# Token-blocked DRAM layout for the normalised FFN input, with matching loads, operand splits and precombined sums, and a DMA-accumulated residual in the value block

A Trainium2 kernel in Tile, reviewed for correctness before it was run.

## The reference

~~~python
import jax, jax.numpy as jnp
from jax import lax
import numpy as np
D_MODEL = 1024
BATCH = 1
SEQ = 2048
DEPTH = 1
CHUNK = 64
D_MIX = D_MODEL
SWA_HEAD_DIM = 64
SWA_HEADS = (D_MIX // 2) // SWA_HEAD_DIM
SWA_KV_HEADS = 2
SWA_WIDTH = SWA_HEADS * SWA_HEAD_DIM
SWA_KV_WIDTH = SWA_KV_HEADS * SWA_HEAD_DIM
WINDOW = 128
WINDOW_CHUNKS = WINDOW // CHUNK
HGRN_HEAD_DIM = 128
HGRN_WIDTH = D_MIX - SWA_WIDTH
HGRN_HEADS = HGRN_WIDTH // HGRN_HEAD_DIM
IN_SIZES = (SWA_WIDTH, SWA_KV_WIDTH, SWA_KV_WIDTH,
            HGRN_WIDTH, HGRN_WIDTH, HGRN_WIDTH, HGRN_WIDTH)
D_IN = sum(IN_SIZES)
IN_SPLITS = [int(v) for v in np.cumsum(IN_SIZES)[:-1]]
MEM_LEN = 256
XATTN_HEADS = 4
XATTN_HEAD_DIM = D_MODEL // XATTN_HEADS
D_FF = ((8 * D_MODEL // 3 + 255) // 256) * 256
RMS_EPS = 1e-6
NEG_INF = -1e30
kernel_name = "hymba_swa_sink_hgrn2_xattn_layer"
def rms_norm(x, g):
    xf = x.astype(jnp.float32)
    y = xf * lax.rsqrt(jnp.mean(xf * xf, axis=-1, keepdims=True) + RMS_EPS)
    return (y * g.astype(jnp.float32)).astype(x.dtype)
def swa_with_sinks(q, k, v, sinks):
    B, T, Hq, Dh = q.shape
    Hkv = k.shape[2]
    G = Hq // Hkv
    NC = T // CHUNK
    WC = WINDOW_CHUNKS
    L = (WC + 1) * CHUNK
    qc = q.reshape(B, NC, CHUNK, Hkv, G, Dh)
    pad = ((0, 0), (WC * CHUNK, 0), (0, 0), (0, 0))
    kc = jnp.pad(k, pad).reshape(B, NC + WC, CHUNK, Hkv, Dh)
    vc = jnp.pad(v, pad).reshape(B, NC + WC, CHUNK, Hkv, Dh)
    kband = jnp.concatenate([kc[:, j:j + NC] for j in range(WC + 1)], axis=2)
    vband = jnp.concatenate([vc[:, j:j + NC] for j in range(WC + 1)], axis=2)
    band_chunk = jnp.arange(NC)[:, None] - WC + jnp.arange(WC + 1)[None, :]
    valid = jnp.repeat(band_chunk >= 0, CHUNK, axis=1)
    s = jnp.einsum('bnqhgd,bnkhd->bnhgqk', qc, kband).astype(jnp.float32) * (Dh ** -0.5)
    s = jnp.where(valid[None, :, None, None, None, :], s, NEG_INF)
    sink = jnp.broadcast_to(sinks.astype(jnp.float32).reshape(1, 1, Hkv, G, 1, 1),
                            (B, NC, Hkv, G, CHUNK, 1))
    p = jax.nn.softmax(jnp.concatenate([s, sink], axis=-1), axis=-1)[..., :L]
    o = jnp.einsum('bnhgqk,bnkhd->bnqhgd', p.astype(v.dtype), vband)
    return o.reshape(B, T, Hq * Dh)
def hgrn2(q, f_logit, i, g, lb, onorm_g):
    B, T, H, Dk = q.shape
    Dv = i.shape[-1]
    NC = T // CHUNK
    f32 = jnp.float32
    qf = jax.nn.silu(q.astype(f32)) * (Dk ** -0.5)
    lbf = lb.astype(f32)
    f = lbf + (1.0 - lbf) * jax.nn.sigmoid(f_logit.astype(f32))
    kf = 1.0 - f
    logf = jnp.log(f)
    def chunks(a):
        return a.reshape(B, NC, CHUNK, H, a.shape[-1]).transpose(0, 3, 1, 2, 4)
    qc, kc, vc, lc = chunks(qf), chunks(kf), chunks(i.astype(f32)), chunks(logf)
    b = jnp.cumsum(lc, axis=3)
    b_mid = b[:, :, :, CHUNK // 2 - 1:CHUNK // 2]
    b_last = b[:, :, :, CHUNK - 1:CHUNK]
    A = jnp.einsum('bhnqd,bhnkd->bhnqk', qc * jnp.exp(b - b_mid), kc * jnp.exp(b_mid - b))
    causal = jnp.tril(jnp.ones((CHUNK, CHUNK), dtype=bool))
    A = jnp.where(causal, A, 0.0)
    o_intra = jnp.einsum('bhnqk,bhnkv->bhnqv', A, vc)
    kv = jnp.einsum('bhnkd,bhnkv->bhndv', kc * jnp.exp(b_last - b), vc)
    decay = jnp.exp(b_last[:, :, :, 0, :])
    def step(S, inp):
        d, u = inp
        return d[..., None] * S + u, S
    S0 = jnp.zeros((B, H, Dk, Dv), f32)
    _, S_prev = lax.scan(step, S0, (jnp.moveaxis(decay, 2, 0), jnp.moveaxis(kv, 2, 0)))
    S_prev = jnp.moveaxis(S_prev, 0, 2)
    o_inter = jnp.einsum('bhnqd,bhndv->bhnqv', qc * jnp.exp(b), S_prev)
    o = (o_intra + o_inter).transpose(0, 2, 3, 1, 4).reshape(B, T, H, Dv)
    o = rms_norm(o, onorm_g) * jax.nn.silu(g.astype(f32))
    return o.reshape(B, T, H * Dv).astype(q.dtype)
def cross_attention(u, m, wq, wk, wv, wo):
    B, T, _ = u.shape
    M = m.shape[1]
    q = (u @ wq).reshape(B, T, XATTN_HEADS, XATTN_HEAD_DIM)
    k = (m @ wk).reshape(B, M, XATTN_HEADS, XATTN_HEAD_DIM)
    v = (m @ wv).reshape(B, M, XATTN_HEADS, XATTN_HEAD_DIM)
    s = jnp.einsum('bthd,bmhd->bhtm', q, k).astype(jnp.float32) * (XATTN_HEAD_DIM ** -0.5)
    p = jax.nn.softmax(s, axis=-1).astype(v.dtype)
    o = jnp.einsum('bhtm,bmhd->bthd', p, v).reshape(B, T, D_MODEL)
    return o @ wo
def setup_inputs(seed: int = 0) -> dict:
    key = jax.random.key(seed)
    ks = jax.random.split(key, 24)
    f32 = jnp.float32
    def nrm(k, shape, scale):
        return jax.random.normal(k, shape, f32) * scale
    def gain(k, shape):
        return 1.0 + 0.05 * jax.random.normal(k, shape, f32)
    return {
        "x": nrm(ks[0], (BATCH, SEQ, D_MODEL), 1.0),
        "mem": nrm(ks[1], (BATCH, MEM_LEN, D_MODEL), 1.0),
        "w_in": nrm(ks[2], (DEPTH, D_MODEL, D_IN), D_MODEL ** -0.5),
        "sinks": nrm(ks[3], (DEPTH, SWA_HEADS), 0.5),
        "hgrn_lb": nrm(ks[4], (DEPTH + 1, HGRN_WIDTH), 0.1),
        "hgrn_onorm": gain(ks[5], (DEPTH, HGRN_HEAD_DIM)),
        "w_out": nrm(ks[6], (DEPTH, D_MIX, D_MODEL), D_MIX ** -0.5),
        "g_mix_pre": gain(ks[7], (DEPTH, D_MODEL)),
        "g_mix_post": gain(ks[8], (DEPTH, D_MODEL)),
        "g_mem": gain(ks[9], (DEPTH, D_MODEL)),
        "g_x_pre": gain(ks[10], (DEPTH, D_MODEL)),
        "g_x_post": gain(ks[11], (DEPTH, D_MODEL)),
        "wq_x": nrm(ks[12], (DEPTH, D_MODEL, D_MODEL), D_MODEL ** -0.5),
        "wk_x": nrm(ks[13], (DEPTH, D_MODEL, D_MODEL), D_MODEL ** -0.5),
        "wv_x": nrm(ks[14], (DEPTH, D_MODEL, D_MODEL), D_MODEL ** -0.5),
        "wo_x": nrm(ks[15], (DEPTH, D_MODEL, D_MODEL), D_MODEL ** -0.5),
        "g_ffn_pre": gain(ks[16], (DEPTH, D_MODEL)),
        "g_ffn_post": gain(ks[17], (DEPTH, D_MODEL)),
        "w_gate": nrm(ks[18], (DEPTH, D_MODEL, D_FF), D_MODEL ** -0.5),
        "w_up": nrm(ks[19], (DEPTH, D_MODEL, D_FF), D_MODEL ** -0.5),
        "w_down": nrm(ks[20], (DEPTH, D_FF, D_MODEL), D_FF ** -0.5),
    }
def reference(x, mem, w_in, sinks, hgrn_lb, hgrn_onorm, w_out, g_mix_pre, g_mix_post,
              g_mem, g_x_pre, g_x_post, wq_x, wk_x, wv_x, wo_x, g_ffn_pre, g_ffn_post,
              w_gate, w_up, w_down):
    B, T, _ = x.shape
    lb_all = jnp.cumsum(jax.nn.softmax(hgrn_lb.astype(jnp.float32), axis=0), axis=0)
    h = x
    for l in range(DEPTH):
        u = rms_norm(h, g_mix_pre[l])
        z = u @ w_in[l]
        qa, ka, va, qh, fh, ih, gh = jnp.split(z, IN_SPLITS, axis=-1)
        ya = swa_with_sinks(qa.reshape(B, T, SWA_HEADS, SWA_HEAD_DIM),
                            ka.reshape(B, T, SWA_KV_HEADS, SWA_HEAD_DIM),
                            va.reshape(B, T, SWA_KV_HEADS, SWA_HEAD_DIM),
                            sinks[l])
        hv = HGRN_WIDTH // HGRN_HEADS
        yh = hgrn2(qh.reshape(B, T, HGRN_HEADS, HGRN_HEAD_DIM),
                   fh.reshape(B, T, HGRN_HEADS, HGRN_HEAD_DIM),
                   ih.reshape(B, T, HGRN_HEADS, hv),
                   gh.reshape(B, T, HGRN_HEADS, hv),
                   lb_all[l].reshape(HGRN_HEADS, HGRN_HEAD_DIM),
                   hgrn_onorm[l])
        y = jnp.concatenate([ya, yh.astype(ya.dtype)], axis=-1) @ w_out[l]
        h = h + rms_norm(y, g_mix_post[l])
        u = rms_norm(h, g_x_pre[l])
        m = rms_norm(mem, g_mem[l])
        y = cross_attention(u, m, wq_x[l], wk_x[l], wv_x[l], wo_x[l])
        h = h + rms_norm(y, g_x_post[l])
        u = rms_norm(h, g_ffn_pre[l])
        y = (jax.nn.silu(u @ w_gate[l]) * (u @ w_up[l])) @ w_down[l]
        h = h + rms_norm(y, g_ffn_post[l])
    return h
_drawn_inputs = setup_inputs
def setup_inputs(seed=0):
    import zlib
    import numpy as np
    out = dict(_drawn_inputs(seed))
    spreads = {}
    factors = {'sinks': 8.0, 'hgrn_lb': 5.468}
    for name, (base, spread) in spreads.items():
        noise = np.random.default_rng([zlib.crc32(name.encode()), seed]).standard_normal(out[name].shape)
        drawn = base * np.exp(spread * noise) if base else spread * noise
        out[name] = __import__('jax').numpy.asarray(drawn.astype(out[name].dtype))
    for name, factor in factors.items():
        out[name] = (out[name] * factor).astype(out[name].dtype)
    return out
~~~

## The kernel before

This version passed the check below.

Parts that the change does not touch are left out, as marked.

~~~python
import contextlib
import itertools
import numpy as np
import concourse.bacc as _bacc
import concourse.bass as bass
import concourse.tile as tile
from concourse import bass_utils, mybir
from concourse.masks import make_identity
F32 = mybir.dt.float32
F32R = mybir.dt.float32r
I32 = mybir.dt.int32
AF = mybir.ActivationFunctionType
ALU = mybir.AluOpType
AX = mybir.AxisListType
P = 128
T = 2048
D = 1024
M = 256
DIN = 2816
DFF = 2816
KT = D // P
NFF = DFF // P
NB = 2
TB = T // NB
NPB = TB // P
NT = T // P
EPS = 1e-6
BIG = 1e30
C_KA, C_VA, C_QH, C_FH, C_IH, C_GH = 512, 640, 768, 1280, 1792, 2304
def f32(ap):
    return ap.bitcast(F32)
def tc_pool(tc, name):
    return tc.tile_pool(name=name, bufs=2, space=bass.MemoryType.PSUM, reuse_waits="tile")
FOUR = {k: (k, 2) for k in "gtsh"}
MOST = dict(g=("m", 6), t=("m", 6), s=("s", 2), h=("s", 2))
class Layer:
# ... lines 37 to 41 left out
    def small(self, role, w=1):
        self._n += 1
        return self.sm.tile([P, w], F32, tag=role, name=f"{role}_{self._n}")
    def io_tile(self, tag):
        self._n += 1
        return self.io.tile([P, D], F32, tag=tag, name=f"{tag}_{self._n}", bufs=3 if tag == "x" else 2)
# ... lines 48 to 50 left out
    def bank(self, kind):
        self._n += 1
        tag, bufs = self.kinds[kind]
        return self.psum.tile([P, 512], F32, tag=tag, name=f"ps{tag}_{self._n}", bufs=bufs)
    def load(self, dst, src):
        self.nc.sync.dma_start(dst, src)
    def store(self, dst, src):
        self.nc.sync.dma_start(dst, src)
    def gain_tile(self):
        self._n += 1
        return self.gp.tile([P, D], F32, tag="g", name=f"g_{self._n}")
    def extra_tile(self):
        self._n += 1
        return self.st_pool.tile([P, D], F32, tag="extra", name=f"extra_{self._n}", bufs=1)
# ... lines 65 to 101 left out
    def raw_tile(self):
        self._n += 1
        return self.wp.tile([P, D], F32, tag="raw", name=f"raw_{self._n}", bufs=3)
    def split_tiles(self):
        self._n += 1
        hi = self.wp.tile([P, D], F32R, tag="hi", name=f"whi_{self._n}", bufs=2)
        lo = self.wp.tile([P, D], F32R, tag="lo", name=f"wlo_{self._n}", bufs=2)
        return hi, lo
    def split(self, raw, hi, lo, engine="P"):
        self.split2(raw, hi, lo, engine)
    def wcols(self, w, c0, engine="P"):
        raw = self.raw_tile()
        self.load(raw.rearrange("p (k c) -> p k c", k=KT), w[:, c0:c0 + P].rearrange("(k p) c -> p k c", p=P))
        hi, lo = self.split_tiles()
        self.split(raw, hi, lo, engine)
        return (hi.rearrange("p (k c) -> p k c", k=KT), lo.rearrange("p (k c) -> p k c", k=KT))
    def mm3(self, ps, pairs):
        nc = self.nc
        n = len(pairs)
        for i, ((ah, al), (bh, bl)) in enumerate(pairs):
            nc.tensor.matmul(ps, ah, bh, start=(i == 0), stop=False)
            nc.tensor.matmul(ps, ah, bl, start=False, stop=False)
            nc.tensor.matmul(ps, al, bh, start=False, stop=(i == n - 1))
    def run(self):
# ... lines 126 to 128 left out
        kw = dict(reuse_waits="tile")
        self.z_d = tc.dram_tile([DIN, T], F32, name="z_d")
        self.y_d = tc.dram_tile([NT, P, D], F32, name="y_d")
        self.un_d = tc.dram_tile([NPB, 2, P, 512], F32, name="un_d")
        self.h1t_d = tc.dram_tile([NT, 2, P, 512], F32, name="h1t_d")
        self.pt_d = tc.dram_tile([NT, 2, P, 512], F32, name="pt_d")
        self.h1_d = tc.dram_tile([T, D], F32, name="h1_d")
        self.h2_d = tc.dram_tile([T, D], F32, name="h2_d")
        self.qk_d = tc.dram_tile([D, D], F32, name="qk_d")
        self.vo_d = tc.dram_tile([D, D], F32, name="vo_d")
        self.u_d = tc.dram_tile([KT, P, T], F32, name="u_d")
        self.h_d = tc.dram_tile([NFF, P, T], F32, name="hid_d")
        self.y2_d = tc.dram_tile([T, D], F32, name="y2_d")
        with (
            tc.tile_pool(name="cst", bufs=1) as self.cst,
            tc.tile_pool(name="sm", bufs=3, **kw) as self.sm,
            tc.tile_pool(name="edge", bufs=1, side="right") as edge,
        ):
            self.consts()
            for pool in (self.cst, edge):
                nc.gpsimd.memset(pool.tile([P, 24], F32, name="pad"), 0.0)
            with (
                tc.tile_pool(name="gp", bufs=1, **kw) as self.gp,
                tc.tile_pool(name="big", bufs=4, **kw) as self.big,
            ):
                self.mix()
    def mix(self):
        tc, I = self.tc, self.I
        kw = dict(reuse_waits="tile")
        with contextlib.ExitStack() as left:
            def pool(name, at, **k):
                return at.enter_context(tc.tile_pool(name=name, bufs=1, **k, **kw))
            self.mc = pool("mc", left)
            self.r_x = self.cst.tile([P, NT], F32, name="r_x")
            with (
                tc.tile_pool(name="t1", bufs=3, **kw) as self.ts,
                tc.tile_pool(name="t2", bufs=3, **kw) as self.tb,
                tc.tile_pool(name="s1", bufs=2, side="right", **kw) as self.st_pool,
# ... lines 167 to 175 left out
            with tc.tile_pool(name="sw", bufs=1, side="right", **kw) as self.sw:
# ... lines 177 to 198 left out
            with tc.tile_pool(name="xp", bufs=1, side="right", **kw) as self.xp:
# ... lines 200 to 221 left out
            with (
                tc.tile_pool(name="t3", bufs=3, **kw) as self.ts,
                tc.tile_pool(name="t4", bufs=3, **kw) as self.tb,
                tc.tile_pool(name="s3", bufs=2, side="right", **kw) as self.st_pool,
# ... lines 226 to 233 left out
    def consts(self):
        nc = self.nc
        self.ident = self.cst.tile([P, P], F32, name="ident")
        make_identity(nc, self.ident)
        self.mhalf = self.cst.tile([P, 8], F32, name="mhalf")
        nc.vector.memset(self.mhalf, -0.5)
    def fold_cross(self):
        nc, ph = self.nc, self.xp
        gx = ph.tile([P, KT], F32, name="gx")
# ... lines 243 to 245 left out
        mT = [ph.tile([P, KT, M], F32R, name=f"mT{i}") for i in range(2)]
        raw_tile = self.raw_tile
        turn = itertools.count()
        def split_tiles():
# ... lines 250 to 252 left out
            return [ph.tile([P, D], F32R, tag=f"w{x}", name=f"w{x}_{self._n}") for x in ("hi", "lo")]
# ... lines 254 to 259 left out
        def projected(w):
            dst = [ph.tile([P, KT, M], F32R, tag=f"kv{i}", name=f"kv{i}_{self._n}") for i in range(2)]
# ... lines 262 to 322 left out
    def mix_consts(self):
        nc, ph = self.nc, self.mc
        I = self.I
        lb = ph.tile([P, 2, 4], F32, name="lb")
# ... lines 327 to 331 left out
        self.fa = ph.tile([P, 4], F32, name="fa")
        self.fb = ph.tile([P, 4], F32, name="fb")
        nc.vector.tensor_scalar(self.fa, t, 0.25, 0.75, ALU.mult, ALU.add)
        nc.vector.tensor_scalar(self.fb, t, -0.25, 0.25, ALU.mult, ALU.add)
        self.sink = ph.tile([P, 8], F32, name="sink")
        self.load(self.sink, I["sinks"][0:1, :].broadcast_to([P, 8]))
        self.nsink = ph.tile([P, 8], F32, name="nsink")
        nc.vector.tensor_scalar_mul(self.nsink, self.sink, -1.0)
        on = ph.tile([P, 1], F32, name="on_raw")
        self.load(on, I["hgrn_onorm"].rearrange("r p -> p r"))
        self.onorm = ph.tile([P, 1], F32, name="onorm")
        nc.vector.tensor_scalar_mul(self.onorm, on, 0.5)
        self.reset = ph.tile([P, 8, 64], F32, name="reset")
        nc.vector.memset(self.reset, 1.0)
        nc.vector.memset(self.reset[:, :, 0:1], 0.0)
        self.dl = ph.tile([P, 4, T // 64 + 1], F32, name="dl")
        nc.vector.memset(self.dl[:, :, 0:1], 0.0)
        self.G = ph.tile([P, NT, 4, 2], F32, name="G")
        self.G1 = ph.tile([P, NT, 4], F32, name="G1")
    def zero_tiles(self):
        nc, ph = self.nc, self.hg
        self.wmask = self.sw.tile([P, M], F32, name="wmask")
# ... lines 354 to 356 left out
        cm = self.io.tile([P, P], F32, tag="u", name="cm", bufs=2)
# ... lines 358 to 360 left out
        self.cmask = ph.tile([P, P], I32, name="cmask")
        nc.vector.tensor_copy(self.cmask, cm)
        self.atz = []
        for i in range(2):
            a = ph.tile([P, 4, P], F32, name=f"atz{i}")
# ... lines 366 to 368 left out
        self.W = ph.tile([P, 4, P], F32, tag="W", name="W0", bufs=2)
        nc.gpsimd.memset(self.W, 0.0)
    ORDER = [(4, 5), (0, 1), (2, 3)] + [(10 + h, 6 + h) for h in range(4)] + [(c, c + 1) for c in range(14, 22, 2)]
    def pair_tile(self):
        self._n += 1
        return self.st_pool.tile([P, 2, D], F32, tag="pair", name=f"pair_{self._n}", bufs=5)
# ... lines 375 to 393 left out
    def in_first(self):
        nc, I = self.nc, self.I
        stage = []
        def x_loads(s, tiles):
            if tiles[0] == 0:
                stage.append(self.tb.tile([P, 4, D], F32, tag="T", name=f"x0_{s}", bufs=3))
# ... lines 400 to 432 left out
        def later(i, *at):
# ... lines 434 to 436 left out
            for q in range(2):
                self.split2(raw[q, 1][:, :, i * P:(i + 1) * P], *parts(1, i, q), "P")
        for s in range(2):
            for q in range(2):
                self._n += 1
                raw[q, s] = self.pair_tile().rearrange("p a d -> p (a d)").rearrange("p (k t) -> p k t", k=4)
        for q in range(2):
            for s in range(2):
                T[key[q, s]] = self.big.tile([P, 2, 4, 512], F32R, tag="big", name=f"u0_{q}{s}")
        second = {}
        def fetch():
            for s in range(2):
                for q in range(2):
# ... lines 450 to 453 left out
                    yield
        beside = [(), (0,), (1, 2), (3,), (4,), (5,), (6,), (7,), (), (), (), ()]
        get = fetch()
        tokens = [[] for _ in range(len(self.ORDER) + 1)]
        blocks = [("s",) + self.in_block(*p, tokens[i], tokens[i + 1], beside[i + 1], get if i > 9 else (), i < 2,
                                         None if i else lambda: x_loads(0, (2, 3)))
                  for i, p in enumerate(self.ORDER)]
        plain = [b[1:4] + ([],) for b in blocks[:2]]
        blocks[:2] = ([(k, stream, out, lambda: iter(()), keep) for k, (stream, out, _, keep) in zip("qu", plain)]
                      + [("v", lambda kind: iter([None]), out, after, keep) for _, out, after, keep in plain])
        phases = self.phases([(lambda i, j, a, n: raw[i, j][:, a:a + n, :], 4, blocks, None, {})], T)
        PE, ACT, DVE, POOL = (getattr(mybir.EngineType, e) for e in ("PE", "Activation", "DVE", "Pool"))
        next(phases)
        self.turns("h", 36)
        x_loads(1, (0, 1))
        scaled(0, 0)
        b0 = first(0, "sh")
# ... lines 471 to 474 left out
        with self.queued(self.traced(POOL), self.traced(DVE)):
            next(phases)
        b1 = first(1, "gt")
        a1, v1 = self.traced(ACT), self.traced(DVE)
        next(phases)
        next(phases)
        x_loads(1, (2, 3))
        scaled(0, 2, a0, v1)
# ... lines 483 to 487 left out
        with self.queued(self.traced(PE)):
            next(phases)
        b3 = first(3, "sh")
        a3, v3 = self.traced(ACT), self.traced(DVE)
        with self.queued(self.traced(PE)):
            next(phases)
        with self.queued(a3):
            for i, b in ((1, b1), (2, b2), (3, b3)):
# ... lines 496 to 513 left out
        for s in range(2):
            u.append([])
            for q in range(2):
                self._n += 1
                t = self.big.tile([P, 2, 4, 512], F32R, tag="big", name=f"u1_{q}{s}")
# ... lines 519 to 528 left out
        S = list(stream)
# ... lines 530 to 539 left out
    def in_block(self, ca, cb, x, ahead, beside, get, plain, between):
# ... lines 541 to 552 left out
        def out(i, j, a, b):
            c0 = (ca, cb)[i] * P
            if plain:
                self._n += 1
                t = self.st_pool.tile([P, 512], F32, tag="part", name=f"zp_{self._n}", bufs=3)
# ... lines 558 to 573 left out
            else:
                self._n += 1
                t = self.st_pool.tile([P, 512], F32, tag="part", name=f"th_{self._n}", bufs=3)
# ... lines 577 to 640 left out
    def decays(self, b, h, f, e1, e2):
        nc = self.nc
        NCB = TB // 64
# ... lines 644 to 668 left out
    def swa_front(self, n, kinds):
# ... lines 670 to 675 left out
        for g in range(2):
            qd = ph.tile([P, 4, P], F32, tag="qd", name=f"qd{n}_{g}", bufs=2)
# ... lines 678 to 680 left out
            q = ph.tile([P, 4, P], F32R, tag="qs", name=f"qs{n}_{g}", bufs=2)
# ... lines 682 to 684 left out
        kr = ph.tile([P, 2, M], F32, tag="kr", name=f"kr{n}")
        kl = ph.tile([P, 2, M], F32R, tag="kl", name=f"kl{n}")
        kh = ph.tile([P, 2, M], F32R, tag="kh", name=f"kh{n}")
# ... lines 688 to 692 left out
        vr = ph.tile([P, P], F32, tag="vr", name=f"vr{n}")
# ... lines 694 to 696 left out
        vst = ph.tile([P, 2, P], F32R, tag="vst", name=f"vst{n}", bufs=3)
# ... lines 698 to 703 left out
        S = []
        for g in range(2):
            mn = self.small("w_mn", 4)
            den = self.small("w_den", 4)
            for i2 in range(2):
                s = ph.tile([P, 2, M], F32, tag="S", name=f"S{n}_{g}{i2}", bufs=6)
# ... lines 710 to 735 left out
    def swa_back(self, n, kinds, S, vs):
# ... lines 737 to 740 left out
        ys = ph.tile([P, 4, P], F32, tag="ys", name=f"ys{n}")
        for g in range(2):
            t = []
            for kb in range(nk):
# ... lines 745 to 748 left out
                th = ph.tile([P, 512], F32R, tag="pth", name=f"pth{n}_{g}{kb}", bufs=3)
                tl = ph.tile([P, 512], F32R, tag="ptl", name=f"ptl{n}_{g}{kb}", bufs=2)
# ... lines 751 to 762 left out
    def hgrn_front(self, n, kinds):
# ... lines 764 to 766 left out
        kinds = itertools.cycle(kinds)
        def get(t, c):
            self.load(t, z[c:c + 512, t0:t0 + P].rearrange("(h p) t -> p h t", p=P))
            return t
        def new(tag, bufs=1, w=P):
            return ph.tile([P, 4, w], F32, tag=tag, name=f"{tag}{n}", bufs=bufs)
# ... lines 773 to 803 left out
    def hgrn_state(self, n, kinds, kt, vt):
        nc, ph = self.nc, self.hg
        prev = self.W
        W = self.W = ph.tile([P, 4, P], F32, tag="W", name=f"W{n}", bufs=2)
# ... lines 808 to 812 left out
    def hgrn_out(self, n, kinds, q6, at, vt, W):
        nc, ph = self.nc, self.hg
        sg = ph.tile([P, 4, P], F32, tag="sg", name=f"sg{n}")
# ... lines 816 to 822 left out
        on = ph.tile([P, 4, P], F32, tag="on", name=f"on{n}")
# ... lines 824 to 832 left out
    def hgrn_last(self, n, kinds, on, sg):
# ... lines 834 to 837 left out
        nc.vector.scalar_tensor_tensor(sg, ps.rearrange("p (h t) -> p h t", h=4), self.onorm[:, 0:1], sg,
                                       ALU.mult, ALU.mult)
        self.store(self.y_d[n, :, 512:1024], sg.rearrange("p k t -> p (k t)"))
    def hgrn(self, pairs, kinds):
        f, o = {}, {}
        for n in itertools.chain(pairs, (None, None)):
# ... lines 844 to 846 left out
            if f:
                m, (q6, at, kt, vt) = f.popitem()
                o[m] = self.hgrn_out(m, kinds, q6, at, vt, self.W)
                self.hgrn_state(m, kinds, kt, vt)
            if n is not None:
                f[n] = self.hgrn_front(n, kinds)
            yield
    def swa(self, pairs, kinds):
        last = None
        for n in itertools.chain(pairs, (None,)):
            cur = None if n is None else (n, kinds(n)) + self.swa_front(n, kinds(n))
            if last is not None:
                self.swa_back(*last)
            last = cur
            yield
    STEPS = {"s": (1, 5, 6, 3, 7, 2, 4), "p": (1, 2, 8, 3), "q": (1, 2), "u": (1, 2), "v": (8, 3)}
    TAKES = {"s": (1,) * 7, "p": (2, 2, 0, 0), "q": (4, 0), "u": (2, 2), "v": (0, 0)}
    BLOCK = {1: (0, 0), 8: (0, 1), 2: (1, 0), 3: (1, 1)}
    def split2(self, raw, hi, lo, engine):
        if engine == "A":
            self.nc.scalar.activation(hi, raw, AF.Copy)
        else:
            self.nc.gpsimd.tensor_scalar(hi, raw, 1.0, 1.0, ALU.mult, ALU.mult)
        self.nc.vector.tensor_tensor(lo, raw, f32(hi), ALU.subtract)
    CHAIN = (5, 7, 6, 4)
    def resident(self, get, nk, key, dst, keep, sums):
        nc = self.nc
        halves = [(0, (nk + 1) // 2), ((nk + 1) // 2, nk)]
        def fetched(a, b):
            if key in self.BLOCK:
                return get(*self.BLOCK[key], a, b - a), None
            if sums:
                return get(key, None, a, b - a), None
            if key == 5:
                return get(0, 1, a, b - a), get(0, 0, a, b - a)
            if key == 7:
                return get(1, 1, a, b - a), get(0, 1, a, b - a)
            if key == 6:
                return keep[7][len(src)], get(0, 0, a, b - a)
            return get(1, 0, a, b - a), keep[6][len(src)]
        def split(a, b, t, o):
            if o is not None:
                nc.vector.tensor_tensor(t, t, o, ALU.add if key == 6 else ALU.subtract)
            self.split2(t, dst[:, 0, a:b], dst[:, 1, a:b], "A")
        src = []
        for a, b in halves:
            t, o = fetched(a, b)
            src.append(t)
            if key in (6, 7):
                keep[key] = src
            yield lambda a=a, b=b, t=t, o=o: split(a, b, t, o)
    def combined(self, get, nk, dst):
        nc = self.nc
        halves = [(0, (nk + 1) // 2), ((nk + 1) // 2, nk)]
        for a, b in halves:
            def put(key, t, o, op):
                with self.behind():
                    nc.vector.tensor_tensor(t, t, o, op)
                self.store(dst[self.CHAIN.index(key), :, a * 512:b * 512], t.rearrange("p k d -> p (k d)"))
            for x, y, key in (((0, 1), (0, 0), 5), ((1, 1), (0, 1), 7), (None, (0, 0), 6), (None, (1, 0), 4)):
                if x:
                    t = get(0, *x, a, b - a)
                o = get(1, *y, a, b - a)
                for _ in range(3):
                    yield
                if key == 4:
                    put(4, o, t, ALU.subtract)
                else:
                    put(key, t, o, ALU.add if key == 6 else ALU.subtract)
                yield
    @contextlib.contextmanager
    def behind(self):
        with contextlib.ExitStack() as at:
            for e in (mybir.EngineType.Activation, mybir.EngineType.DVE):
                if self.last.get(e) is not None:
                    at.enter_context(self.tc.issue_after(self.last[e]))
            yield
# ... lines 924 to 928 left out
    def streamed(self, load, nk, kind, engine=None, tiles=False, blocked=False):
# ... lines 930 to 934 left out
        for j in range(2):
            self._n += 1
            t = self.ts.tile([P, 4, 256], F32, tag="raw", name=f"sraw_{self._n}", bufs=self.raws)
# ... lines 938 to 949 left out
        if kind == "u":
            t = self.tb.tile([P, 4, 2, 4, P], F32R, tag="T", name="S_u", bufs=3)
            room += [t[:, i] for i in range(4)]
        def made(src, e):
            self._n += 1
            t = room.pop(0) if room else self.ts.tile([P, 2, 4, P], F32R, tag="S", name=f"S_{self._n}", bufs=5)
# ... lines 956 to 958 left out
        def combine(a, b, op):
            self._n += 1
            t = self.st_pool.tile([P, 4, P], F32, tag="sum", name=f"sum_{self._n}", bufs=3)[:, :nk, :]
# ... lines 962 to 988 left out
    def seven(self, S, T, nk, out, addend):
# ... lines 990 to 993 left out
        def copy(ps, i, j):
            self._n += 1
            t = self.st_pool.tile([P, 512], F32, tag="part", name=f"part_{self._n}", bufs=3)
# ... lines 997 to 1024 left out
    def eight(self, S, T, nk, out):
        for kind in "uv":
            keep = keep if kind == "v" else []
            yield from self.plain(S, T, nk, out, keep, kind)
    def plain(self, S, T, nk, out, keep, kind):
        x, y = self.bank("g"), self.bank("t")
        if kind == "q":
# ... lines 1032 to 1064 left out
    def phases(self, jobs, first, prologue=None):
# ... lines 1066 to 1079 left out
        if first:
            for i, p in enumerate(first):
# ... lines 1082 to 1085 left out
                slots[i] = ("A", uses[k][-1], i)
        def fetch(n, tile):
            def get(i, j, a, c):
                t = tile().rearrange("p (k d) -> p k d", d=512)[:, :c]
                if j is None:
                    self.load(t.rearrange("p k d -> p (k d)"), jobs[n][3][self.CHAIN.index(i), :, a * 512:(a + c) * 512])
                else:
                    jobs[n][0](t, i, j, a, c)
                return t
            return jobs[n][0] if first else get
        def lag(k):
            return 2 if k[1] in self.BLOCK or jobs[k[0]][3] is not None else 0
        def split(g):
            if pending and pending[0][0] <= g:
                _, k, f = pending.pop(0)
                f()
                left[k] -= 1
                return True
            return False
        def half(g, tile):
            if current[0] is None:
                if not queue:
                    return False
                free = min(slots, key=lambda s: s[1])
                if free[1] > g:
                    return False
                n, p, _ = k = queue.pop(0)
                slots.remove(free)
                slots.append((free[0], uses[k][-1], free[2]))
                self._n += 1
                dst = (self.big if free[0] == "A" else self.tb).tile(
                    [P, 2, 4, 512], F32R, tag="big" if free[0] == "A" else "T", name=f"T_{self._n}",
                    bufs=4 if free[0] == "A" else 3)[:, :, :jobs[n][1]]
                T[k] = dst
                left[k] = 2
                current[:] = [(k, self.resident(fetch(n, tile), jobs[n][1], p, dst, keep[n], jobs[n][3] is not None)), 0]
            k, f = current[0]
            pending.append((g + lag(k), k, next(f)))
            current[1] += 1
            if current[1] == 2:
                next(f, None)
                current[0] = None
            return True
        class Ready(dict):
            def __getitem__(_, p):
                q = next(q for q in range(g, len(steps)) if steps[q][2] == p)
                n, i, _ = steps[q]
                key = (n, p, i > len(jobs[n][2]) // 2 if p == 8 else 0)
                while left.get(key, 1):
                    if not split(len(steps)):
                        assert half(g - 1, self.row_tile), (g, key, queue[:3], slots)
                return T[key]
        blocks = [b for job in jobs for b in job[2]]
        streams, ready, made = [], [], [0]
        def stream(at):
            if at < len(blocks):
                streams.append(blocks[at][1](blocks[at][0]))
                next(streams[-1])
        def upto(count):
            while made[0] < count:
                s = next(streams[0], None)
                if s is None:
                    streams.pop(0)
                    continue
                ready.append(s)
                made[0] += 1
        if not first:
# ... lines 1153 to 1162 left out
            yield
        after = []
        g = 0
        at = 0
        self.last = {}
        fresh = False
        for _, nk, bl, _, beside in jobs:
            for i, (kind, _, out, follow, addend) in enumerate(bl):
                stream(at + 1)
                after += [f() for f in beside.get(i, ())]
                run = (self.seven(ready, Ready(), nk, out, addend) if kind == "s" else
                       self.eight(ready, Ready(), nk, out) if kind == "p" else
                       self.plain(ready, Ready(), nk, out, addend, kind))
                change = kind == "s" and i == len(bl) - 1
                for q in range(len(self.STEPS[kind])):
                    for _ in range(1 if g or not first else 3):
# ... lines 1179 to 1185 left out
                    for _ in range(1 if kind == "s" else 2):
                        for f in list(after):
                            if next(f, after) is after:
                                after.remove(f)
                        if pending and lag(pending[0][1]):
# ... lines 1191 to 1194 left out
                        if not first or g > 1:
                            half(g, self.row_tile)
                    if change or kind == "s" and fresh:
                        split(g)
                        if change and q in (0, 3, 6):
                            half(g, self.row_tile)
                    g += 1
                after.append(follow())
# ... lines 1203 to 1207 left out
    def transposed(self, y, t):
# ... lines 1209 to 1216 left out
        return tv
    def blocked(self, y, t):
        for h in range(2):
            hs = slice(h * 512, (h + 1) * 512)
            self.nc.vector.transpose(t[:, hs].rearrange("p (b k j) -> p b k j", b=4, k=4),
                                     y[:, hs].rearrange("p (k b i) -> p b k i", b=4, k=4))
        return t
    def store_blocked(self, dst, t):
        for a in range(4):
            self.store(dst[:, :, a * P:(a + 1) * P].rearrange("h (b i) s -> i (h b) s", b=4),
                       t[a * 32:(a + 1) * 32, :].rearrange("i (g s) -> i g s", g=8))
    def store_transposed(self, dst, n, tv):
        self.store(dst[:, :, n * P:(n + 1) * P].rearrange("k p t -> p k t"), tv)
    def w_out(self, t, i, j, k0, n):
        for s in range(1 if i else 2):
            d = t if i else t[64 * s:64 * s + 64]
            r = 512 + k0 * P if i else 256 * s + 64 * k0
            p = P if i else 64
            self.load(d, self.I["w_out"][r:r + p * n, j * 512:(j + 1) * 512].rearrange("(k p) d -> p k d", p=p))
    def sums(self, name, src, nk, *tiles):
        dst = self.tc.dram_tile([4, P, nk * 512], F32, name=name)
        def get(which, i, j, k0, n):
            t = tiles[which]().rearrange("p (k d) -> p k d", d=512)[:, :n]
            src(t, i, j, k0, n)
            return t
        return dst, lambda: self.combined(get, nk, dst)
    def token_sums(self, a, o, n):
        nc = self.nc
        nc.vector.tensor_tensor(a[:, 4:8], a[:, 4:8], a[:, 0:4], ALU.subtract)
        nc.vector.tensor_tensor(a[:, 0:4], a[:, 0:4], o[:, 0:4], ALU.subtract)
        yield
        nc.vector.tensor_tensor(o[:, 0:4], o[:, 0:4], a[:, 4:8], ALU.add)
        nc.vector.tensor_tensor(o[:, 4:8], o[:, 4:8], o[:, 0:4], ALU.subtract)
        for c, t in enumerate((a[:, 0:4], a[:, 4:8], o[:, 0:4], o[:, 4:8])):
            self.store(self.u0_s[c].rearrange("p (k t) -> p k t", k=4)[:, :, n * P:(n + 1) * P], t)
        yield
    def jobs(self):
        I = self.I
        def weights(src, r0, nk):
            return lambda t, i, j, k0, n: self.load(
                t, src[r0 + (i * nk + k0) * P:r0 + (i * nk + k0 + n) * P, j * 512:(j + 1) * 512]
                .rearrange("(k p) d -> p k d", p=P))
        def ffn_u(b):
            return lambda t, i, j, k0, n: self.load(
                t, self.u_d[4 * i + k0:4 * i + k0 + n, :, b * TB + j * 512:b * TB + (j + 1) * 512]
                .rearrange("k p t -> p k t"))
        def kinds(blocks, n=0, last="p"):
            return [("p" if i < n else last if i == len(blocks) - 1 else "s",) + b for i, b in enumerate(blocks)]
        def sums(name, src, nk, other=None):
            return self.sums(name, src, nk, self.extra_tile, other or self.gain_tile)
        def in_turn(*what):
            return lambda: itertools.chain.from_iterable(w() for w in what)
        qk, vo = weights(self.qk_d, 0, 4), weights(self.vo_d, 0, 4)
        down = [(weights(I["w_down"], f0 * P, nk), f0, nk) for f0, nk in ((0, 3), (6, 4), (14, 4))]
        qk_s, vo_s = sums("qk_s", qk, 4, self.row_tile), sums("vo_s", vo, 4)
        u_s = sums("u_s", ffn_u(1), 4)
        self.u0_s = self.tc.dram_tile([4, P, 4 * 512], F32, name="u0_s")
        d_s = [sums(f"d_s{c}", src, nk) for c, (src, _, nk) in enumerate(down)]
        jobs = [(self.w_out, 4, kinds([self.mixed_block(n) for n in range(0, NT, 2)], 1), self.out_sums, {1: [qk_s[1]]}),
                (qk, 4, kinds([self.score_block(n) for n in range(0, NT, 2)]), qk_s[0], {1: [vo_s[1]]}),
                (vo, 4, kinds([self.value_block(n) for n in range(0, NT, 2)]), vo_s[0], {})]
        for b in range(NB):
            beside = {2: [in_turn(*(d[1] for d in d_s))]} if b else {4: [u_s[1]]}
            jobs.append((ffn_u(b), 4, kinds([blk for f in range(0, NFF, 2) for blk in self.hidden_blocks(b, f)], 0, "s"),
                         u_s[0] if b else self.u0_s, beside))
        for c, (src, f0, nk) in enumerate(down):
            jobs.append((src, nk, kinds([self.down_block(c, f0, nk, n) for n in range(0, NT, 2)], 0, "s"), d_s[c][0], {}))
        return jobs
    def row_tile(self):
        self._n += 1
        return self.st_pool.tile([P, D], F32, tag="row", name=f"row_{self._n}", bufs=12)
    def rows_of(self, src, n):
        t = self.row_tile()
        self.load(t, src[n * P:(n + 1) * P, :])
        return t
    def tokens(self, src, n):
        return lambda kind: self.streamed(lambda t, j: self.load(
            t, src[n:n + 2, :, 512 * j:512 * j + 512].rearrange("i p c -> p i c")), 4, kind, "A", tiles=True)
    def blocks(self, src, n):
        return lambda kind: self.streamed(lambda t, j: self.load(
            t, src[n:n + 2, j].rearrange("i p c -> p i c")), 4, kind, "A", tiles=True, blocked=True)
    def mean_square(self, a, to):
        self._n += 1
        junk = self.st_pool.tile([P, 512], F32, tag="part", name=f"junk_{self._n}", bufs=3)
# ... lines 1301 to 1314 left out
    def squared(self, d, a, b, to):
# ... lines 1316 to 1320 left out
        self.mean_square(d, to)
    def add(self, d, src, n):
        self.nc.gpsimd.dma_start(d, src[n * P:(n + 1) * P, :], accum_op=ALU.add)
    def add_to(self, dst, n, t):
        self.nc.gpsimd.dma_start(dst[n * P:(n + 1) * P, :], t, accum_op=ALU.add)
    def mixed_block(self, n):
        nc = self.nc
        y, x, ss = {}, [], []
# ... lines 1329 to 1353 left out
        return self.tokens(self.y_d, n), out, after, None
    def score_block(self, n):
        nc = self.nc
        p, den = {}, {}
# ... lines 1358 to 1373 left out
        def after():
# ... lines 1375 to 1382 left out
            for i in range(2):
                self.store_blocked(self.pt_d[n + i], self.blocked(p[i], self.row_tile()))
                yield
        return self.blocks(self.h1t_d, n), out, after, None
    def value_block(self, n):
        nc = self.nc
        y, ss, u, o = {}, [], {}, {}
        def out(i, j, a, b):
            if not y:
                ss.append(self.small("q_s", 4))
            if i not in y:
                y[i] = self.row_tile()
                if n == 0 and len(y) == 1:
                    self.g_x_post = self.gain(self.I["g_x_post"])
                    self.g_ffn_pre = self.extra_tile()
                    self.load(self.g_ffn_pre, self.I["g_ffn_pre"][0:1, :].broadcast_to([P, D]))
            self.squared(y[i][:, j * 512:(j + 1) * 512], a, b, ss[0][:, 2 * i + j:2 * i + j + 1])
        def after():
            r = self.rstds(ss[0])
            s2 = self.small("q_s", 4)
            x = [self.rows_of(self.h1_d, n + i) for i in range(2)]
            for i in range(2):
                nc.vector.scalar_tensor_tensor(y[i], y[i], r[:, i:i + 1], self.g_x_post, ALU.mult, ALU.mult)
            yield
            yield
            for i in range(2):
                nc.vector.tensor_tensor(y[i], y[i], x[i], ALU.add)
                self.store((self.out if n < NT - 2 else self.h2_d)[(n + i) * P:(n + i + 1) * P, :], y[i])
                yield
            for i in range(2):
                self.mean_squares(y[i], i, s2)
                yield
            r = self.rstds(s2)
            yield
            for i in range(2):
                nc.vector.scalar_tensor_tensor(y[i], y[i], r[:, i:i + 1], self.g_ffn_pre, ALU.mult, ALU.mult)
                yield
            for i in range(2):
                u[i] = self.transposed(y[i], y[i])
                self.store_transposed(self.u_d, n + i, u[i])
                if 4 <= n < 8:
                    o[i] = self.row_tile().rearrange("p (k t) -> p k t", k=KT)
                    self.load(o[i], self.u_d[:, :, (n - 4 + i) * P:(n - 3 + i) * P].rearrange("k p t -> p k t"))
                yield
            if o:
                yield
                for i in range(2):
                    yield from self.token_sums(u[i], o[i], n - 4 + i)
        return self.blocks(self.pt_d, n), out, after, None
    def hidden_blocks(self, b, f):
        nc = self.nc
        act = {}
        def stream(w):
            return lambda kind: self.streamed(lambda t, j: self.load(
                t, w[j * 512:(j + 1) * 512, f * P:(f + 2) * P].rearrange("(k p) c -> p k c", p=P)), 4, kind, "A")
        def gate(i, j, a, c):
            if i not in act:
                act[i] = self.row_tile()
            d = act[i][:, j * 512:(j + 1) * 512]
            if c is not None:
                nc.vector.tensor_tensor(d, a, c, ALU.add)
                a = d
            nc.scalar.activation(d, a, AF.Silu)
        done = []
        def up(i, j, a, c):
            d = act[i][:, j * 512:(j + 1) * 512]
            if c is not None:
                nc.vector.tensor_tensor(c, a, c, ALU.add)
                a = c
            nc.vector.tensor_tensor(d, a, d, ALU.mult)
            done.append((i, j))
            if (i, 1 - j) in done:
                self.store(self.h_d[f + i, :, b * TB:(b + 1) * TB], act[i])
        def nothing():
            return iter(())
        return [(stream(self.I["w_gate"]), gate, nothing, None), (stream(self.I["w_up"]), up, nothing, None)]
    def down_block(self, c, f0, nk, n):
        nc = self.nc
        last = f0 + 2 * nk == NFF
        end = last and n == NT - 2
        late = last and n >= NT - 4
# ... lines 1464 to 1529 left out
NAMES = ("x", "mem", "w_in", "sinks", "hgrn_lb", "hgrn_onorm", "w_out", "g_mix_pre", "g_mix_post", "g_mem",
         "g_x_pre", "g_x_post", "wq_x", "wk_x", "wv_x", "wo_x", "g_ffn_pre", "g_ffn_post", "w_gate", "w_up",
         "w_down")
FLAT = ("x", "mem", "w_in", "w_out", "wq_x", "wk_x", "wv_x", "wo_x", "w_gate", "w_up", "w_down")
def kernel(**inputs):
# ... lines 1535 to 1539 left out
    I = {k: nc.dram_tensor(f"in_{k}_dram", v.shape, mybir.dt.from_np(v.dtype), kind="ExternalInput").ap()
         for k, v in host.items()}
    out = nc.dram_tensor("out_0_dram", (T, D), F32, kind="ExternalOutput").ap()
# ... lines 1543 to 1547 left out
~~~

## The change

The FFN input `u_d` moves from a feature-major layout to the token-tile layout `[NT, 2, P, 512]` already used for `h1t_d` and `pt_d`, so `value_block` can use `blocked` and `store_blocked` instead of a full transpose. The FFN jobs then load whole token tiles, and `resident` undoes the 32-column blocking while it splits the operand into its high and low parts, selected by a new `bytoken` field in each job. The combined operands in `u0_s` keep the blocked layout, so both store and load are contiguous. The residual `h1_d` is added into `y` by an accumulating DMA, which removes two row tiles and two vector adds per block.

~~~diff
--- before.py
+++ after.py
@@ -135,9 +135,9 @@
         self.h1_d = tc.dram_tile([T, D], F32, name="h1_d")
         self.h2_d = tc.dram_tile([T, D], F32, name="h2_d")
         self.qk_d = tc.dram_tile([D, D], F32, name="qk_d")
         self.vo_d = tc.dram_tile([D, D], F32, name="vo_d")
-        self.u_d = tc.dram_tile([KT, P, T], F32, name="u_d")
+        self.u_d = tc.dram_tile([NT, 2, P, 512], F32, name="u_d")
         self.h_d = tc.dram_tile([NFF, P, T], F32, name="hid_d")
         self.y2_d = tc.dram_tile([T, D], F32, name="y2_d")
         with (
             tc.tile_pool(name="cst", bufs=1) as self.cst,
@@ -460,9 +460,9 @@
                   for i, p in enumerate(self.ORDER)]
         plain = [b[1:4] + ([],) for b in blocks[:2]]
         blocks[:2] = ([(k, stream, out, lambda: iter(()), keep) for k, (stream, out, _, keep) in zip("qu", plain)]
                       + [("v", lambda kind: iter([None]), out, after, keep) for _, out, after, keep in plain])
-        phases = self.phases([(lambda i, j, a, n: raw[i, j][:, a:a + n, :], 4, blocks, None, {})], T)
+        phases = self.phases([(lambda i, j, a, n: raw[i, j][:, a:a + n, :], 4, blocks, None, {}, False)], T)
         PE, ACT, DVE, POOL = (getattr(mybir.EngineType, e) for e in ("PE", "Activation", "DVE", "Pool"))
         next(phases)
         self.turns("h", 36)
         x_loads(1, (0, 1))
@@ -868,9 +868,9 @@
         else:
             self.nc.gpsimd.tensor_scalar(hi, raw, 1.0, 1.0, ALU.mult, ALU.mult)
         self.nc.vector.tensor_tensor(lo, raw, f32(hi), ALU.subtract)
     CHAIN = (5, 7, 6, 4)
-    def resident(self, get, nk, key, dst, keep, sums):
+    def resident(self, get, nk, key, dst, keep, sums, bytoken):
         nc = self.nc
         halves = [(0, (nk + 1) // 2), ((nk + 1) // 2, nk)]
         def fetched(a, b):
             if key in self.BLOCK:
@@ -886,8 +886,13 @@
             return get(1, 0, a, b - a), keep[6][len(src)]
         def split(a, b, t, o):
             if o is not None:
                 nc.vector.tensor_tensor(t, t, o, ALU.add if key == 6 else ALU.subtract)
+            if bytoken:
+                t = t.rearrange("p n (a k c) -> p k (n a) c", a=4, k=4)
+                self.split2(t, *(dst[:, e, :, a * P:b * P].rearrange("p k (m c) -> p k m c", c=32) for e in range(2)),
+                            "A")
+                return
             self.split2(t, dst[:, 0, a:b], dst[:, 1, a:b], "A")
         src = []
         for a, b in halves:
             t, o = fetched(a, b)
@@ -1117,9 +1122,10 @@
                     [P, 2, 4, 512], F32R, tag="big" if free[0] == "A" else "T", name=f"T_{self._n}",
                     bufs=4 if free[0] == "A" else 3)[:, :, :jobs[n][1]]
                 T[k] = dst
                 left[k] = 2
-                current[:] = [(k, self.resident(fetch(n, tile), jobs[n][1], p, dst, keep[n], jobs[n][3] is not None)), 0]
+                current[:] = [(k, self.resident(fetch(n, tile), jobs[n][1], p, dst, keep[n], jobs[n][3] is not None,
+                                                jobs[n][5])), 0]
             k, f = current[0]
             pending.append((g + lag(k), k, next(f)))
             current[1] += 1
             if current[1] == 2:
@@ -1165,9 +1171,9 @@
         g = 0
         at = 0
         self.last = {}
         fresh = False
-        for _, nk, bl, _, beside in jobs:
+        for _, nk, bl, _, beside, _ in jobs:
             for i, (kind, _, out, follow, addend) in enumerate(bl):
                 stream(at + 1)
                 after += [f() for f in beside.get(i, ())]
                 run = (self.seven(ready, Ready(), nk, out, addend) if kind == "s" else
@@ -1247,20 +1253,19 @@
         yield
         nc.vector.tensor_tensor(o[:, 0:4], o[:, 0:4], a[:, 4:8], ALU.add)
         nc.vector.tensor_tensor(o[:, 4:8], o[:, 4:8], o[:, 0:4], ALU.subtract)
         for c, t in enumerate((a[:, 0:4], a[:, 4:8], o[:, 0:4], o[:, 4:8])):
-            self.store(self.u0_s[c].rearrange("p (k t) -> p k t", k=4)[:, :, n * P:(n + 1) * P], t)
+            self.store(self.u0_s[c, :, n * 512:(n + 1) * 512], t.rearrange("p k t -> p (k t)"))
         yield
     def jobs(self):
         I = self.I
         def weights(src, r0, nk):
             return lambda t, i, j, k0, n: self.load(
                 t, src[r0 + (i * nk + k0) * P:r0 + (i * nk + k0 + n) * P, j * 512:(j + 1) * 512]
                 .rearrange("(k p) d -> p k d", p=P))
         def ffn_u(b):
-            return lambda t, i, j, k0, n: self.load(
-                t, self.u_d[4 * i + k0:4 * i + k0 + n, :, b * TB + j * 512:b * TB + (j + 1) * 512]
-                .rearrange("k p t -> p k t"))
+            return lambda t, i, j, n0, n: self.load(
+                t, self.u_d[b * NPB + 4 * j + n0:b * NPB + 4 * j + n0 + n, i].rearrange("n p c -> p n c"))
         def kinds(blocks, n=0, last="p"):
             return [("p" if i < n else last if i == len(blocks) - 1 else "s",) + b for i, b in enumerate(blocks)]
         def sums(name, src, nk, other=None):
             return self.sums(name, src, nk, self.extra_tile, other or self.gain_tile)
@@ -1271,17 +1276,17 @@
         qk_s, vo_s = sums("qk_s", qk, 4, self.row_tile), sums("vo_s", vo, 4)
         u_s = sums("u_s", ffn_u(1), 4)
         self.u0_s = self.tc.dram_tile([4, P, 4 * 512], F32, name="u0_s")
         d_s = [sums(f"d_s{c}", src, nk) for c, (src, _, nk) in enumerate(down)]
-        jobs = [(self.w_out, 4, kinds([self.mixed_block(n) for n in range(0, NT, 2)], 1), self.out_sums, {1: [qk_s[1]]}),
-                (qk, 4, kinds([self.score_block(n) for n in range(0, NT, 2)]), qk_s[0], {1: [vo_s[1]]}),
-                (vo, 4, kinds([self.value_block(n) for n in range(0, NT, 2)]), vo_s[0], {})]
+        jobs = [(self.w_out, 4, kinds([self.mixed_block(n) for n in range(0, NT, 2)], 1), self.out_sums, {1: [qk_s[1]]}, False),
+                (qk, 4, kinds([self.score_block(n) for n in range(0, NT, 2)]), qk_s[0], {1: [vo_s[1]]}, False),
+                (vo, 4, kinds([self.value_block(n) for n in range(0, NT, 2)]), vo_s[0], {}, False)]
         for b in range(NB):
             beside = {2: [in_turn(*(d[1] for d in d_s))]} if b else {4: [u_s[1]]}
             jobs.append((ffn_u(b), 4, kinds([blk for f in range(0, NFF, 2) for blk in self.hidden_blocks(b, f)], 0, "s"),
-                         u_s[0] if b else self.u0_s, beside))
+                         u_s[0] if b else self.u0_s, beside, True))
         for c, (src, f0, nk) in enumerate(down):
-            jobs.append((src, nk, kinds([self.down_block(c, f0, nk, n) for n in range(0, NT, 2)], 0, "s"), d_s[c][0], {}))
+            jobs.append((src, nk, kinds([self.down_block(c, f0, nk, n) for n in range(0, NT, 2)], 0, "s"), d_s[c][0], {}, False))
         return jobs
     def row_tile(self):
         self._n += 1
         return self.st_pool.tile([P, D], F32, tag="row", name=f"row_{self._n}", bufs=12)
@@ -1399,15 +1404,14 @@
             self.squared(y[i][:, j * 512:(j + 1) * 512], a, b, ss[0][:, 2 * i + j:2 * i + j + 1])
         def after():
             r = self.rstds(ss[0])
             s2 = self.small("q_s", 4)
-            x = [self.rows_of(self.h1_d, n + i) for i in range(2)]
             for i in range(2):
                 nc.vector.scalar_tensor_tensor(y[i], y[i], r[:, i:i + 1], self.g_x_post, ALU.mult, ALU.mult)
-            yield
-            yield
+                self.add(y[i], self.h1_d, n + i)
+            for _ in range(3):
+                yield
             for i in range(2):
-                nc.vector.tensor_tensor(y[i], y[i], x[i], ALU.add)
                 self.store((self.out if n < NT - 2 else self.h2_d)[(n + i) * P:(n + i + 1) * P, :], y[i])
                 yield
             for i in range(2):
                 self.mean_squares(y[i], i, s2)
@@ -1417,18 +1421,20 @@
             for i in range(2):
                 nc.vector.scalar_tensor_tensor(y[i], y[i], r[:, i:i + 1], self.g_ffn_pre, ALU.mult, ALU.mult)
                 yield
             for i in range(2):
-                u[i] = self.transposed(y[i], y[i])
-                self.store_transposed(self.u_d, n + i, u[i])
-                if 4 <= n < 8:
-                    o[i] = self.row_tile().rearrange("p (k t) -> p k t", k=KT)
-                    self.load(o[i], self.u_d[:, :, (n - 4 + i) * P:(n - 3 + i) * P].rearrange("k p t -> p k t"))
-                yield
-            if o:
-                yield
+                self.store_blocked(self.u_d[n + i], self.blocked(y[i], self.row_tile()))
+                yield
+            if 4 <= n < 8:
+                t = {}
+                for m in (n - 4, n, n - 3, n + 1):
+                    t[m] = self.row_tile()
+                    self.load(t[m].rearrange("p (h c) -> p h c", h=2), self.u_d[m].rearrange("h p c -> p h c"))
+                    t[m] = t[m].rearrange("p (k t) -> p k t", k=KT)
+                for _ in range(2):
+                    yield
                 for i in range(2):
-                    yield from self.token_sums(u[i], o[i], n - 4 + i)
+                    yield from self.token_sums(t[n + i], t[n - 4 + i], n - 4 + i)
         return self.blocks(self.pt_d, n), out, after, None
     def hidden_blocks(self, b, f):
         nc = self.nc
         act = {}
~~~

## The check

The check is the build for the chip, then a run in the instruction-level simulator with its race detector on. The run must end, and the outputs must be finite and agree with the reference within bounds. The ways it can end:

A. it passes
B. a data race: two accesses to the same memory (SBUF, PSUM or DRAM) that nothing orders, a PSUM bank conflict among them
C. a semaphore race: a wait that different increments can meet, or an increment or clear that is not ordered with a wait and can change what the wait sees
D. deadlock or hang: instructions wait on each other for ever, whether the build finds the cycle, the simulator stops, or the run times out
E. NaN or inf turns up in an output or on the way
F. wrong values: finite, but they differ from the reference by more than the check allows
G. a read of memory that was never written or still holds another tile's data, or an access out of bounds
H. the build refuses the kernel: no space, an operand or instruction that the hardware rules do not allow, or a check of the builder such as low-precision accumulation
I. the chip stops the program with an error

## The review, before the run

**Layout, highest risk.**
- `blocked` transposes 32x32 blocks, as the Trainium skill's VectorE page describes. It gives t[32a+i, 512h+128b+32k+j] = y[32a+j, 512h+128k+32b+i].
- `store_blocked` places that at u_d[n, h, 32b+i, 128a+32k+j]. So u_d[n, h, p, (a k c)] holds token 128n+32a+c and feature 512h+128k+p.
- `ffn_u` reads `self.u_d[b * NPB + 4 * j + n0:..., i]`, where i is the feature half and j the token half. This matches `BLOCK`.
- In `split`, `"p n (a k c) -> p k (n a) c"` can merge n and a, because stride 512 = 4·128.
- The destination `dst[:, e, :, a * P:b * P]` viewed as `(m c)` puts token 128(a+n)+32a'+c at its own column, where a' is the 32-token block. Both halves, (0,2) and (2,4), fill 512 tokens for all four k.
- Each operand has three free dimensions, shape [P,4,8,32]. `blocked` already issues patterns of that rank.

**Sums.**
- With `sums` true, the chain keys load `jobs[n][3]` columns `a*512:(a+c)*512`, now indexed by token tile.
- `token_sums` stores `u0_s[c, :, n * 512:(n + 1) * 512]`. In a loaded tile, `[:, 0:4]` is feature half 0 and `[:, 4:8]` is half 1.
- The four results are keys 5, 7, 6, 4, in `CHAIN` order. n=4 writes tiles 0 and 1; n=6 writes tiles 2 and 3, so all 2048 columns are written.
- `combined` for `u_s` is elementwise on equal layouts, so it stays consistent.

**Trace order of `u0_s`, the place that deserves the least trust.** The follow-up is now longer. A load traced before its store would read unwritten DRAM.
- For n=6, advances 1–7 run in block 8, 8–14 in block 10, and 15 onward in block 12.
- The yields put `store_blocked` at advances 11 and 12, the loads at 13, tile 2's store at 16 and tile 3's at 18. Advance 18 is step q=3 of block 12.
- Key 5 of the value job is last used at q=1 of block 12. `half` therefore takes key 8 at q=1,2, FFN key 1 at q=3,4 and FFN key 5 at q=5,6.
- The second half of key 5, tiles 2 and 3, is read at q=6. That is three steps after the store; the old code had five.
- FFN key 1 needs only u_d tiles 0–3, which are long written.
- `u_s` starts at block 4 of the first FFN job. The n=14 follow-up ends in block 1.

**Row slots (`bufs=12`).**
- Start of block 10 or 12: two generations of y (4) plus four loaded tiles make 8.
- q=2 of block 12: 4 y, 2 remaining sum tiles and 2 fetches make 8. At q=3 the last sum tiles end before `blocked(8)` takes one.
- The final "p" block: 6 y, about 4 fetches and one blocked tile make 11. Dropping `x` offsets the new tiles.
- Program order never needs a thirteenth slot, so first-write order does not close a cycle.

**Residual.**
- `scalar_tensor_tensor` writes y[i], `self.add` accumulates into it, then the store and `mean_squares` read it.
- Tile orders all of these on y[i], and h1_d is a tracked `dram_tile`.
- The accumulate is issued from gpsimd, the path that the Trainium skill's DMA page requires.
- The DMA only adds h1 to the scaled y in fp32, as the vector add did.

**DRAM ordering of `u_d`.** Every tile is written once. The reload of n and n+1 follows its stores in trace order, and Tile puts a completion wait between them. There is no write-after-read.

**Python plumbing.** All visible jobs have six fields, the loop unpacks six, and `resident` receives `jobs[n][5]`. `split2(t, *(…), "A")` is legal. Hidden code that still unpacks five fields is a small residual risk.

**Untouched.** Stationary streams and gain/extra tiles keep their use. `g_ffn_pre` is last read in FFN block 1, before `extra` is reused at block 4.

Chances: A 88%, B 2%, C 0.5%, D 3%, E 0.5%, F 2%, G 2%, H 2%, I 0%.
Forecast: A.

## The result

The version passed the check. It also gave the right result on a Trainium2 chip.

## An earlier try

An earlier version of this change produced NaN or inf:

~~~text
NonfiniteError: u0_s_6525 has 65536 nan elements, 50%
~~~

From that version to this one:

~~~diff
--- before.py
+++ after.py
@@ -1419,25 +1419,27 @@
             r = self.rstds(s2)
             yield
             for i in range(2):
                 nc.vector.scalar_tensor_tensor(y[i], y[i], r[:, i:i + 1], self.g_ffn_pre, ALU.mult, ALU.mult)
                 yield
             for i in range(2):
                 self.store_blocked(self.u_d[n + i], self.blocked(y[i], self.row_tile()))
                 yield
             if 4 <= n < 8:
+                t = {}
+                for m in (n - 4, n, n - 3, n + 1):
+                    t[m] = self.row_tile()
+                    self.load(t[m].rearrange("p (h c) -> p h c", h=2), self.u_d[m].rearrange("h p c -> p h c"))
+                    t[m] = t[m].rearrange("p (k t) -> p k t", k=KT)
+                for _ in range(2):
+                    yield
                 for i in range(2):
-                    t = [self.row_tile() for _ in range(2)]
-                    for m, r in zip((n + i, n - 4 + i), t):
-                        self.load(r.rearrange("p (h c) -> p h c", h=2), self.u_d[m].rearrange("h p c -> p h c"))
-                    for _ in range(3):
-                        yield
-                    yield from self.token_sums(*(r.rearrange("p (k t) -> p k t", k=KT) for r in t), n - 4 + i)
+                    yield from self.token_sums(t[n + i], t[n - 4 + i], n - 4 + i)
         return self.blocks(self.pt_d, n), out, after, None
     def hidden_blocks(self, b, f):
         nc = self.nc
         act = {}
         def stream(w):
             return lambda kind: self.streamed(lambda t, j: self.load(
                 t, w[j * 512:(j + 1) * 512, f * P:(f + 2) * P].rearrange("(k p) c -> p k c", p=P)), 4, kind, "A")
         def gate(i, j, a, c):
             if i not in act:
~~~

## Which parts matter

Each of these was run through the same check:

- the change without its part at lines 139 to 464 (from `self.u_d = tc.dram_tile([KT, P, T], F32, name="u_d")`) of the kernel before: was refused by the build ("ValueError: not enough values to unpack (expected 6, got 5) /   line 154, in run: self.mix() /   line 171, in mix: u = self.in_first()")
- the change without its part at lines 1121 to 1169 (from `current[:] = [(k, self.resident(fetch(n, tile), jobs[n][1], p, dst, ke`) of the kernel before: was refused by the build ("ValueError: too many values to unpack (expected 5) /   line 154, in run: self.mix() /   line 171, in mix: u = self.in_first()")

## Why

**Sum stores ahead of their loads.** This is where an earlier try broke.
- Numbering the generator advances of the n=6 follow-up, `store_blocked` runs in advances 11 and 12, and all four tile loads run in 13. Advance 14 only yields. `token_sums` then stores tile 2 in advance 16 and tile 3 in advance 18.
- Blocks n=8, 10 and 12 are kind "s", with seven steps and one advance per step. Advance 18 is therefore step q=3 of block n=12, and advance 21 is q=6.
- In that block keys 5, 6 and 7 of the value job are last used at q=1, 2 and 4. By the slot rule `if free[1] > g`, key 8 loads at q=1 and 2. FFN key 1 loads at q=3 and 4, and FFN key 5 at q=5 and 6.
- The second half of key 5 holds token tiles 2 and 3. It is traced three steps after tile 3's store.

**The earlier try.**
- It loaded two tiles per trip of `for i in range(2)` and yielded three times in each trip. By the same count its stores fell in advances 17 and 22.
- Tile 2 was then ready at q=6, but tile 3's store came one advance after the load at 21.
- The message fits: "65536 nan elements, 50%". One half-operand read is 128 × 1024 = 131072 elements, and one token tile is 128 × 512 = 65536. Exactly one of two tiles was missing.
- Tile orders a load only after stores already traced, so no wait could repair this.
- The fix hoists all four loads and shares one pair of bare yields. This moves the last store from 22 to 18.

**Layout.**
- After `blocked` and `store_blocked`, `u_d[n, h]` holds feature 512h+128k+p and token 128n+32a+c at column `(a k c)`.
- `ffn_u` reads it with the feature half as `i` and the token half as `j`.
- `t.rearrange("p n (a k c) -> p k (n a) c", a=4, k=4)` undoes the blocking into `dst[:, e, :, a * P:b * P]`.
- `token_sums` now stores at `n * 512:(n + 1) * 512` in the same blocked layout. Its four results match `CHAIN = (5, 7, 6, 4)` in order and in sign.
- Keeping the old strided store would have mixed two layouts. The expected result is finite wrong values (not run).

**Residual.** `scalar_tensor_tensor` writes `y[i]`, `self.add(y[i], self.h1_d, n + i)` accumulates into it, and the store and `mean_squares` read it. All four touch one Tile-tracked tile, so Tile orders them. The addends are those of the old vector add, in fp32.

**Later reads of `u_d`.** FFN job 0 needs tiles 0 to 7. The n=14 follow-up writes the last tiles in advances 11 and 12, which fall in block 1 of that job. `u_s` starts only at block 4.

**Job tuple.** The two part-left-out runs decide this point only. With the `in_first` job left at five fields, the build says "expected 6, got 5". With the consumer loop left at five, it says "too many values to unpack (expected 5)". Both stop in `in_first`, so they say nothing about the layout of `u_d`.

**Not settled.** No run isolates the `split` rearrangement, the accumulating DMA or the row-slot count. They are known only to work together. The message does not name the step of the bad load, and part of the queue set-up is left out above. The step is inferred from the count and the matching element numbers.

## On a chip

This version also gave the right result on a Trainium2 chip. An accumulating DMA reads its destination and writes it later: the Trainium skill's DMA page says that another DMA's write landing in between is lost, and asks for a wait on the earlier DMA's semaphore. Here the waits come from Tile's tracking of `y[i]`. That unwritten DRAM would show up on a chip as clearly as the simulator's NaN rests on nothing shown.

## The review in hindsight

The forecast was right. The deciding step was the section "Trace order of `u0_s`, the place that deserves the least trust". It numbered the generator's advances, found tile 3's store at advance 18 (q=3), found the load at q=6, and concluded "That is three steps after the store; the old code had five."

The earlier try supports that count. The same method puts its last store at advance 22, one past the load at 21, and the NaN message shows exactly one tile of a two-tile read missing. The review therefore named the one place where an earlier form of the change had broken, and gave the new version's margin correctly.

The layout derivation reached the right mapping, and the chip result agrees with it. The remaining doubt, "Hidden code that still unpacks five fields", was closed by the passing build. One side remark is off by one. The old store put each token tile inside all four feature groups, so both half-loads of FFN key 5 needed tile 3. The first of them, at q=5, came four steps after the old store at advance 16 (q=1), not five.

## What to carry to other kernels

When work is spread over generator steps that interleave with a prefetch queue, number every yield and compare the step of each DRAM store with the step of the load that needs it. Automatic dependency tracking orders a load only after stores already traced, so one yield too many can turn a correct schedule into a read of unwritten memory. In a NaN message, divide the element counts by the tile and load sizes: the ratio can show how many tiles were missing.
